# Final norm tail: squares of the last feature tile moved to the root row buffer, one spread bank instead of two, scaling from SBUF, and the last output store split

A Trainium2 kernel in raw Bass, reviewed for correctness before it was run.

## The reference

~~~python
import math
import jax, jax.numpy as jnp
from jax import lax
import numpy as np
D_MODEL = 1024
BATCH = 1
SEQ = 512
DEPTH = 1
DEC_BATCH = 1
DEC_SEQ = 64
PAST_LEN = 512
CHUNK = 64
HEAD_DIM = 64
A_HEADS = 8
A_KV_HEADS = 2
A_GROUP = A_HEADS // A_KV_HEADS
WINDOW = 128
WIN_CHUNKS = WINDOW // CHUNK
B_HEADS = 4
D_FF = 2816
ROPE_THETA = 10000.0
RMS_EPS = 1e-6
Q_BLOCK = 128
A_Q_COLS = A_HEADS * HEAD_DIM
A_KV_COLS = A_KV_HEADS * HEAD_DIM
B_QK_COLS = 2 * B_HEADS * HEAD_DIM
B_V_COLS = B_HEADS * 2 * HEAD_DIM
IN_COLS = A_Q_COLS + 2 * A_KV_COLS + 2 * B_QK_COLS + B_V_COLS
MIX_WIDTH = A_Q_COLS + B_V_COLS
SCALE = HEAD_DIM ** -0.5
NEG = -1e30
kernel_name = "hybrid_swa_sink_diff_attn_macaron_step"
def rmsnorm(x, g):
    xf = x.astype(jnp.float32)
    y = xf * lax.rsqrt(jnp.mean(xf * xf, axis=-1, keepdims=True) + RMS_EPS)
    return (y * g.astype(jnp.float32)).astype(x.dtype)
def swiglu(x, wg, wu, wd):
    return (jax.nn.silu(x @ wg) * (x @ wu)) @ wd
def rope(x, pos):
    half = HEAD_DIM // 2
    inv = ROPE_THETA ** (-jnp.arange(half, dtype=jnp.float32) / half)
    ang = pos.astype(jnp.float32)[:, None] * inv[None, :]
    cos, sin = jnp.cos(ang)[:, None, :], jnp.sin(ang)[:, None, :]
    xf = x.astype(jnp.float32)
    x1, x2 = xf[..., :half], xf[..., half:]
    return jnp.concatenate([x1 * cos - x2 * sin, x2 * cos + x1 * sin], axis=-1).astype(x.dtype)
def sink_softmax(s, sink):
    m = jnp.maximum(jnp.max(s, axis=-1, keepdims=True), sink)
    p = jnp.exp(s - m)
    return p / (jnp.sum(p, axis=-1, keepdims=True) + jnp.exp(sink - m))
def swa_prompt(q, k, v, sinks):
    b, s = q.shape[:2]
    nc = s // CHUNK
    qc = q.reshape(b, nc, CHUNK, A_KV_HEADS, A_GROUP, HEAD_DIM)
    def band(t):
        tc = t.reshape(b, nc, CHUNK, A_KV_HEADS, HEAD_DIM)
        tp = jnp.pad(tc, ((0, 0), (WIN_CHUNKS, 0), (0, 0), (0, 0), (0, 0)))
        return jnp.concatenate([tp[:, j:j + nc] for j in range(WIN_CHUNKS + 1)], axis=2)
    kb, vb = band(k), band(v)
    key_chunk = jnp.arange(nc)[:, None] - WIN_CHUNKS + jnp.arange(WIN_CHUNKS + 1)[None, :]
    valid = jnp.repeat(key_chunk >= 0, CHUNK, axis=1)
    sc = jnp.einsum('bcqkgd,bcskd->bckgqs', qc, kb, preferred_element_type=jnp.float32) * SCALE
    sc = jnp.where(valid[None, :, None, None, None, :], sc, NEG)
    p = sink_softmax(sc, sinks.astype(jnp.float32).reshape(1, 1, A_KV_HEADS, A_GROUP, 1, 1))
    o = jnp.einsum('bckgqs,bcskd->bcqkgd', p.astype(v.dtype), vb)
    return o.reshape(b, s, A_Q_COLS)
def swa_sample(q, k_all, v_all, sinks):
    b, t = q.shape[:2]
    sc = jnp.einsum('btkgd,bskd->bkgts', q, k_all, preferred_element_type=jnp.float32) * SCALE
    p = sink_softmax(sc, sinks.astype(jnp.float32).reshape(1, A_KV_HEADS, A_GROUP, 1, 1))
    o = jnp.einsum('bkgts,bskd->btkgd', p.astype(v_all.dtype), v_all)
    return o.reshape(b, t, A_Q_COLS)
def diff_weights(sc, lam):
    p = jax.nn.softmax(sc, axis=-1)
    p = p.reshape(p.shape[0], B_HEADS, 2, p.shape[2], p.shape[3])
    return p[:, :, 0] - lam * p[:, :, 1]
def diff_prompt(q, k, v, lam):
    b, s = q.shape[:2]
    nq = s // Q_BLOCK
    qb = q.reshape(b, nq, Q_BLOCK, 2 * B_HEADS, HEAD_DIM).transpose(1, 0, 2, 3, 4)
    key_chunk = jnp.arange(s) // CHUNK
    def one_block(args):
        qblk, i = args
        q_chunk = (i * Q_BLOCK + jnp.arange(Q_BLOCK)) // CHUNK
        sc = jnp.einsum('bqnd,bsnd->bnqs', qblk, k, preferred_element_type=jnp.float32) * SCALE
        sc = jnp.where(key_chunk[None, :] <= q_chunk[:, None], sc, NEG)
        a = diff_weights(sc, lam)
        return jnp.einsum('bhqs,bshe->bqhe', a.astype(v.dtype), v)
    o = lax.map(one_block, (qb, jnp.arange(nq)))
    return o.transpose(1, 0, 2, 3, 4).reshape(b, s, B_HEADS, 2 * HEAD_DIM)
def diff_sample(q, k_all, v_all, lam):
    sc = jnp.einsum('btnd,bsnd->bnts', q, k_all, preferred_element_type=jnp.float32) * SCALE
    a = diff_weights(sc, lam)
    return jnp.einsum('bhts,bshe->bthe', a.astype(v_all.dtype), v_all)
def layer(x, pos, cache, lp, lam_init):
    (g_ffn1, w1g, w1u, w1d, g_mix, w_in, sinks, lq1, lk1, lq2, lk2,
     g_subln, w_out, g_ffn2, w2g, w2u, w2d) = lp
    b, s = x.shape[:2]
    h = x + 0.5 * swiglu(rmsnorm(x, g_ffn1), w1g, w1u, w1d)
    u = rmsnorm(h, g_mix)
    proj = u @ w_in
    cuts = [int(c) for c in np.cumsum([A_Q_COLS, A_KV_COLS, A_KV_COLS, B_QK_COLS, B_QK_COLS])]
    qa, ka, va, qb, kb, vb = jnp.split(proj, cuts, axis=-1)
    qa = rope(qa.reshape(b, s, A_HEADS, HEAD_DIM), pos).reshape(b, s, A_KV_HEADS, A_GROUP, HEAD_DIM)
    ka = rope(ka.reshape(b, s, A_KV_HEADS, HEAD_DIM), pos)
    va = va.reshape(b, s, A_KV_HEADS, HEAD_DIM)
    qb = rope(qb.reshape(b, s, 2 * B_HEADS, HEAD_DIM), pos)
    kb = rope(kb.reshape(b, s, 2 * B_HEADS, HEAD_DIM), pos)
    vb = vb.reshape(b, s, B_HEADS, 2 * HEAD_DIM)
    lq1f, lk1f = lq1.astype(jnp.float32), lk1.astype(jnp.float32)
    lq2f, lk2f = lq2.astype(jnp.float32), lk2.astype(jnp.float32)
    lam = jnp.exp(jnp.sum(lq1f * lk1f)) - jnp.exp(jnp.sum(lq2f * lk2f)) + lam_init
    if cache is None:
        oa = swa_prompt(qa, ka, va, sinks)
        ob = diff_prompt(qb, kb, vb, lam)
        keep = min(WINDOW, s)
        new = (ka[:, s - keep:], va[:, s - keep:], kb, vb)
    else:
        ca_k, ca_v, cb_k, cb_v = cache
        keep = ca_k.shape[1]
        ka_all = jnp.concatenate([ca_k, ka], axis=1)
        va_all = jnp.concatenate([ca_v, va], axis=1)
        oa = swa_sample(qa, ka_all, va_all, sinks)
        ob = diff_sample(qb, jnp.concatenate([cb_k, kb], axis=1), jnp.concatenate([cb_v, vb], axis=1), lam)
        new = (ka_all[:, -keep:], va_all[:, -keep:], kb, vb)
    ob = (rmsnorm(ob, g_subln) * (1.0 - lam_init)).reshape(b, s, B_V_COLS)
    h = h + jnp.concatenate([oa, ob], axis=-1) @ w_out
    h = h + 0.5 * swiglu(rmsnorm(h, g_ffn2), w2g, w2u, w2d)
    return h, new
def setup_inputs(seed: int = 0) -> dict:
    key = jax.random.key(seed)
    ks = jax.random.split(key, 24)
    nrm = jax.random.normal
    a_cache = min(WINDOW, PAST_LEN)
    return {
        "x_prompt": nrm(ks[0], (BATCH, SEQ, D_MODEL), jnp.float32),
        "x_sample": nrm(ks[1], (DEC_BATCH, DEC_SEQ, D_MODEL), jnp.float32),
        "cache_a_k": nrm(ks[2], (DEPTH, DEC_BATCH, a_cache, A_KV_HEADS, HEAD_DIM), jnp.float32),
        "cache_a_v": nrm(ks[3], (DEPTH, DEC_BATCH, a_cache, A_KV_HEADS, HEAD_DIM), jnp.float32),
        "cache_b_k": nrm(ks[4], (DEPTH, DEC_BATCH, PAST_LEN, 2 * B_HEADS, HEAD_DIM), jnp.float32),
        "cache_b_v": nrm(ks[5], (DEPTH, DEC_BATCH, PAST_LEN, B_HEADS, 2 * HEAD_DIM), jnp.float32),
        "ffn1_norm": 1.0 + 0.02 * nrm(ks[6], (DEPTH, D_MODEL), jnp.float32),
        "ffn1_w_gate": nrm(ks[7], (DEPTH, D_MODEL, D_FF), jnp.float32) * D_MODEL ** -0.5,
        "ffn1_w_up": nrm(ks[8], (DEPTH, D_MODEL, D_FF), jnp.float32) * D_MODEL ** -0.5,
        "ffn1_w_down": nrm(ks[9], (DEPTH, D_FF, D_MODEL), jnp.float32) * D_FF ** -0.5,
        "mix_norm": 1.0 + 0.02 * nrm(ks[10], (DEPTH, D_MODEL), jnp.float32),
        "w_in": nrm(ks[11], (DEPTH, D_MODEL, IN_COLS), jnp.float32) * D_MODEL ** -0.5,
        "attn_sinks": 0.5 * nrm(ks[12], (DEPTH, A_HEADS), jnp.float32),
        "lambda_q1": 0.1 * nrm(ks[13], (DEPTH, HEAD_DIM), jnp.float32),
        "lambda_k1": 0.1 * nrm(ks[14], (DEPTH, HEAD_DIM), jnp.float32),
        "lambda_q2": 0.1 * nrm(ks[15], (DEPTH, HEAD_DIM), jnp.float32),
        "lambda_k2": 0.1 * nrm(ks[16], (DEPTH, HEAD_DIM), jnp.float32),
        "subln_norm": 1.0 + 0.02 * nrm(ks[17], (DEPTH, 2 * HEAD_DIM), jnp.float32),
        "w_out": nrm(ks[18], (DEPTH, MIX_WIDTH, D_MODEL), jnp.float32) * MIX_WIDTH ** -0.5,
        "ffn2_norm": 1.0 + 0.02 * nrm(ks[19], (DEPTH, D_MODEL), jnp.float32),
        "ffn2_w_gate": nrm(ks[20], (DEPTH, D_MODEL, D_FF), jnp.float32) * D_MODEL ** -0.5,
        "ffn2_w_up": nrm(ks[21], (DEPTH, D_MODEL, D_FF), jnp.float32) * D_MODEL ** -0.5,
        "ffn2_w_down": nrm(ks[22], (DEPTH, D_FF, D_MODEL), jnp.float32) * D_FF ** -0.5,
        "final_norm": 1.0 + 0.02 * nrm(ks[23], (D_MODEL,), jnp.float32),
    }
def reference(x_prompt, x_sample, cache_a_k, cache_a_v, cache_b_k, cache_b_v,
              ffn1_norm, ffn1_w_gate, ffn1_w_up, ffn1_w_down, mix_norm, w_in, attn_sinks,
              lambda_q1, lambda_k1, lambda_q2, lambda_k2, subln_norm, w_out,
              ffn2_norm, ffn2_w_gate, ffn2_w_up, ffn2_w_down, final_norm):
    past = cache_b_k.shape[2]
    pos_p = jnp.arange(x_prompt.shape[1])
    pos_s = past + jnp.arange(x_sample.shape[1])
    hp, hs = x_prompt, x_sample
    new_p, new_s = [], []
    for l in range(DEPTH):
        lp = (ffn1_norm[l], ffn1_w_gate[l], ffn1_w_up[l], ffn1_w_down[l], mix_norm[l], w_in[l],
              attn_sinks[l], lambda_q1[l], lambda_k1[l], lambda_q2[l], lambda_k2[l], subln_norm[l],
              w_out[l], ffn2_norm[l], ffn2_w_gate[l], ffn2_w_up[l], ffn2_w_down[l])
        lam_init = 0.8 - 0.6 * math.exp(-0.3 * l)
        hp, sp = layer(hp, pos_p, None, lp, lam_init)
        hs, ss = layer(hs, pos_s, (cache_a_k[l], cache_a_v[l], cache_b_k[l], cache_b_v[l]), lp, lam_init)
        new_p.append(sp)
        new_s.append(ss)
    y_prompt = rmsnorm(hp, final_norm)
    y_sample = rmsnorm(hs, final_norm)
    new_a_k_prompt = jnp.stack([t[0] for t in new_p])
    new_a_v_prompt = jnp.stack([t[1] for t in new_p])
    new_b_k_prompt = jnp.stack([t[2] for t in new_p])
    new_b_v_prompt = jnp.stack([t[3] for t in new_p])
    new_a_k_sample = jnp.stack([t[0] for t in new_s])
    new_a_v_sample = jnp.stack([t[1] for t in new_s])
    new_b_k_sample = jnp.stack([t[2] for t in new_s])
    new_b_v_sample = jnp.stack([t[3] for t in new_s])
    return (y_prompt, y_sample, new_a_k_prompt, new_a_v_prompt, new_b_k_prompt, new_b_v_prompt,
            new_a_k_sample, new_a_v_sample, new_b_k_sample, new_b_v_sample)
_drawn_inputs = setup_inputs
def setup_inputs(seed=0):
    import zlib
    import numpy as np
    out = dict(_drawn_inputs(seed))
    spreads = {}
    factors = {'ffn1_norm': 5.35,
     'mix_norm': 2.901,
     'attn_sinks': 64.0,
     'lambda_k1': 3.125,
     'lambda_k2': 2.813,
     'subln_norm': 40.203,
     'ffn2_norm': 23.699,
     'final_norm': 24.406,
     'cache_b_k': 8.0,
     'cache_b_v': 8.0}
    for name, (base, spread) in spreads.items():
        noise = np.random.default_rng([zlib.crc32(name.encode()), seed]).standard_normal(out[name].shape)
        drawn = base * np.exp(spread * noise) if base else spread * noise
        out[name] = __import__('jax').numpy.asarray(drawn.astype(out[name].dtype))
    for name, factor in factors.items():
        out[name] = (out[name] * factor).astype(out[name].dtype)
    return out
~~~

## The kernel before

This version passed the check below.

Parts that the change does not touch are left out, as marked.

~~~python
import concourse.bass as bass
import numpy as np
from concourse import mybir
from contextlib import ExitStack
FP32 = mybir.dt.float32
FP32R = mybir.dt.float32r
ALU = mybir.AluOpType
ACT = mybir.ActivationFunctionType
AX = mybir.AxisListType
P = 128
D_MODEL, D_FF = 1024, 2816
SEQ, DEC = 512, 64
TOK = SEQ + DEC
HALF = TOK // 2
HALF_TILES = -(-HALF // 128)
CHUNK, HEAD = 64, 64
PAST, A_PAST = 512, 128
KD = D_MODEL // P
KF = D_FF // P
PLAIN = 5
PAIRED = 8
TAIL_FROM = 2 * PAIRED
TAIL = KF - TAIL_FROM
KH = KD // 2
PAIRS = 4
B_HEADS = 4
SEQ_TILES = SEQ // P
TOK_TILES = SEQ_TILES + 1
V_COLS = 640
V_HALF = V_COLS // 2
V_K = KD // 2
RAW_SLOTS, BIG_SLOTS = 3, 2
RAW_SMALL, RAW_BIG = 1280, 1536
RAW_WIDTH = 4608
PART = KH * P
PARTS = 7
H_TILES = PAIRED // 2 * PARTS // 2
X_AT = H_TILES - KD
EPS = 1e-6
NEG = -1e30
SCALE = HEAD ** -0.5
LAM_INIT = 0.2
BANK = 512
TILES = ["ka", "qa0", "qa1", "qa2", "qa3"] + [f"{n}b{h}" for h in range(B_HEADS) for n in "kq"]
LEAD = 2
FILL_START = (3, 3)
FILL = ((0, 1), (1, 3), (0, 0), (3, 1), (0, 3), (2, 0), (1, 0), (1, 0), (1, 0), (1, 3), (1, 1), (1, 0), (1, 0), (1, 1), (5, 0), (3, 0), (1, 0), (4, 0), (0, 0), (4, 1), (0, 3), (0, 5), (3, 0), (0, 4), (3, 1), (0, 3), (0, 5), (5, 0), (0, 1), (2, 3), (1, 2), (0, 2), (4, 0), (0, 0), (3, 1), (0, 2), (1, 1), (2, 2), (4, 0), (2, 14))
ACT_SPLITS = (0, 3, 0, 2, 1, 2, 3, 2, 0, 2, 1, 0, 0, 1, 3, 4)
DVE_SPLITS = (1, 8, 7, 9, 0, 9, 3, 3, 2, 4, 6, 0, 9, 6, 4, 8)
ACT_ROOTS = (1, 0, 0, 0)
DVE_ROOTS = (1, 0, 1, 0)
ROOT_ROUNDS = (1, 1, 1, 4)
HEAD_ROUNDS = (2, 5, 3, 6)
EARLY_FIRST = 2
SCORES_FIRST = (5, 15, 16, 19, 24, 27, 29)
V_BLOCKS = 4
PERIODS = [("st", f) for f in range(PLAIN, PAIRED + 1)] + [("sd", 0, e) for e in range(KH)]
PERIODS += [("st", f) for f in range(PAIRED + 1, TAIL_FROM + 1)] + [("sd", 1, e) for e in range(KH)]
PERIODS += [("st", f) for f in range(TAIL_FROM + 1, KF)] + [("sd", 2, e) for e in range(KH - 1)]
N_PERIODS = len(PERIODS)
PERIOD_AT = {k: p for p, k in enumerate(PERIODS)}
BRIDGE = PERIOD_AT[("sd", 2, 0)]
SDS = sum(k[0] == "sd" for k in PERIODS)
ORDER = [KD - 2] + list(range(KD - 2)) + [KD - 1]
FINISHED = {BRIDGE: (0,), BRIDGE + 1: (1, 2), BRIDGE + 2: (3, 4)}
DOWN_SPLIT = 4
LATE = 2048
# ... lines 68 to 71 left out
FIRST_TILES = 2
FIRST_BLOCKS = [("qk", b) for b in range(FIRST_TILES)] + [("v", c) for c in range(V_BLOCKS)]
# ... lines 74 to 119 left out
LOAD, GROUP, UNIT, LANDING, ROOM = make_counts()
# ... lines 121 to 124 left out
H_EVENTS = [("B", 1), ("A", 1), ("A", 3), ("B", 3)]
# ... lines 126 to 134 left out
SPLIT_X, SPLIT_Y, SPLIT_Z = 0, 2176, 1024
SPLIT_LAST = 2560
GENERIC = FIRST_BLOCKS + [("qk", b) for b in range(FIRST_TILES, len(TILES))]
GENERIC += [(half, p) for half in ("oa", "ob") for p in range(KH)] + [("gu", 1, 0, 0), ("gu", 1, 0, 1), ("gu", 1, 1, 0)]
THREE_FROM = len(FIRST_BLOCKS)
# ... lines 140 to 163 left out
FILLERS = [(b, k) for b in range(len(TILES) + KH) for k in range(KD)]
LAST_FILLER = len(TILES) + KH
OA_FROM, OB_FROM = len(TILES) * KD, len(FILLERS)
# ... lines 167 to 171 left out
WARM_UP = 30
SPREAD_AT = 2
Y_GP = 2
# ... lines 175 to 237 left out
UNITS, ROUNDS, EVENTS = make_schedule()
# ... lines 239 to 267 left out
ACT_EVENTS = with_roots(with_splits(ACT_SPLITS), ACT_ROOTS)
DVE_EVENTS = with_roots(with_splits(DVE_SPLITS), DVE_ROOTS)
# ... lines 270 to 272 left out
def hybrid_step(nc, a, o):
    stack = ExitStack()
    with stack:
        def sb(name, shape, dt=FP32, where=stack):
            return where.enter_context(nc.sbuf_tensor(name, shape, dt))
        def sem(name):
            return stack.enter_context(nc.semaphore(name))
# ... lines 280 to 282 left out
        w_lo = sb("w_lo", [P, PARTS * PART], FP32R)
        rrow = sb("rrow", [P, TOK])
        side = sb("side", [P, 8, HALF])
        ones = sb("ones", [P, P])
        ident = sb("ident", [P, P])
        r_col = sb("r_col", [P, 2, 8])
        eps = sb("eps", [P, 1])
        gains = sb("gains", [P, 4, KD])
        with ExitStack() as ffn_mem:
# ... lines 292 to 296 left out
            gate = sb("gate", [P, TOK], FP32, ffn_mem)
        sq, ssq, h_even, up = (side[:, 2 * n:2 * n + 2, :].rearrange("p t n -> p (t n)") for n in range(4))
        pair_hi, pair_lo = (h.rearrange("p s (t n) -> p (s t) n", t=2) for h in (h_hi, h_lo))
        snaps = comb[:, 1]
# ... lines 301 to 309 left out
        with ExitStack() as att_mem:
# ... lines 311 to 322 left out
            q_b = am("q_b", [P, 2, SEQ])
            probs_t = am("probs_t", [P, 2, BANK])
            o_b = am("o_b", [P, 2, TOK_TILES, P])
            sq_o = am("sq_o", [P, TOK_TILES, P])
            k_a = am("k_a", [P, SEQ])
            q_diag = am("q_diag", [P, 2, P])
            k_all_a = am("k_all_a", [P, A_PAST + DEC])
            v_past_a = am("v_past_a", [P, P])
            small = am("small", [P, 16 + 4 + 1 + 4 * HEAD])
            ident2 = am("ident2", [P, DEC])
            diag = am("diag", [P, DEC])
            st = am("st", [P, 2, 8, 4])
            ss_o = am("ss_o", [P, 5, 2, 8])
            lam = am("lam", [P, 27])
            mix_lo = am("mix_lo", [P, KD, TOK], FP32R)
        turned, rope_x = ssq, sq
        sink_p = small[:, 0:16].rearrange("p (t n) -> p t n", t=PAIRS)
        sink_s = small[:, 16:20]
        gsub = small[:, 20:21]
        lvec = small[:, 21:21 + 4 * HEAD].rearrange("p (n d) -> p n d", n=4)
        acc = stack.enter_context(nc.psum_tensor("acc", [P, 8, BANK], FP32))
        NORM_BANK, FINAL_BANK, SPREAD_BANK, COPY_BANK = 6, 0, 2, 4
        x_in = [sem(f"x_in{i}") for i in range(KD // 2)]
        gains_in = sem("gains_in")
        consts_in = sem("consts_in")
        ident_in = sem("ident_in")
        col_done = sem("col_done")
        diag_ready = sem("diag_ready")
        spread = sem("spread")
        cache_in = sem("cache_in")
        raw_in = [sem(f"raw_in{s}") for s in range(RAW_SLOTS + BIG_SLOTS)]
        down_in = sem("down_in")
        parts_in = [sem(f"parts_in{s}") for s in range(BIG_SLOTS)]
        raw_sum = [sem(f"raw_sum{s}") for s in range(BIG_SLOTS)]
        hi_ready = sem("hi_ready")
        split_ready = sem("split_ready")
        block_used = sem("block_used")
        sum_ready = sem("sum_ready")
        comb_ready = sem("comb_ready")
        chi_ready = sem("chi_ready")
        c_ready = sem("c_ready")
        snapped = sem("snapped")
        c21_out = sem("c21_out")
# ... lines 366 to 373 left out
        sq_ready = sem("sq_ready")
        ssq_added = sem("ssq_added")
        uhi_ready = sem("uhi_ready")
        u_ready = sem("u_ready")
# ... lines 378 to 430 left out
        T_BANK, O_BANK = 6, 7
        OUT_BANK = (2, 0, 4, 6, 0, 2, 4, 6)
        V_BANK = [2, 3, 0, 4, 5]
        V_SUM_BANK, TOK_SUM_BANK = 4, 2
        A_BANK, B_BANK, C_BANK = (0, 4), (1, 5), (2, 6)
        PRODUCTS = ((A_BANK, 0, B11), (C_BANK, 3, Q5), (A_BANK, 4, Q6), (B_BANK, 1, B21), (A_BANK, 5, Q7),
# ... lines 437 to 474 left out
        DOWN_BANK = (3, 7)
# ... lines 476 to 518 left out
        def _(sp):
# ... lines 520 to 554 left out
            for i in range(KD // 2):
                sp.dma_start(res[:, 2 * i:2 * i + 2, :], a["x"][:, 2 * i:2 * i + 2, :]).then_inc(x_in[i], 16)
                if i == 0:
                    load_gate_up(0, 0, 0)
# ... lines 559 to 588 left out
                    sp.dma_start(o["ak_s"], k_all_a[:, DEC:A_PAST + DEC]).then_inc(kv_stored, 16)
                    sp.dma_start(o["av_p"], v_new[:, SEQ_TILES - 1, 0:P]).then_inc(kv_stored, 16)
                    sp.dma_start(o["av_s"][0:DEC, :], v_past_a[DEC:A_PAST, :]).then_inc(kv_stored, 16)
                    sp.dma_start(o["av_s"][DEC:A_PAST, :], v_new[0:DEC, SEQ_TILES, 0:P]).then_inc(kv_stored, 16)
                    sp.dma_start(o["bv_p"], v_new[:, 0:SEQ_TILES, P:V_COLS]).then_inc(kv_stored, 16)
                    sp.dma_start(o["bv_s"], v_new[0:DEC, SEQ_TILES, P:V_COLS]).then_inc(kv_stored, 16)
                if b >= 8 and b % 2 == 0:
                    h = (b - 8) // 2
                    sp.wait_ge(rope_done, TILES.index(f"kb{h}") + 1)
                    sp.dma_start(o["bk_p"][h], k_b[:, h % 2, :]).then_inc(k_stored[h], 16)
            for i in range(2 * KH):
                load_block((("oa", "ob")[i // KH], i % KH), a["w_out"][i], KD * P)
                if i == 2:
                    sp.wait_ge(rope_done, len(TILES))
                    h = B_HEADS - 1
                    sp.dma_start(o["bk_p"][h], k_b[:, h % 2, :]).then_inc(k_stored[h], 16)
                    sp.dma_start(o["bk_s"], k_all_b[:, :, PAST:PAST + DEC]).then_inc(bs_stored, 16)
            load_ffn(1)
            for t in range(2):
                tok = slice(t * HALF, (t + 1) * HALF)
                for d in range(Y_GP, KD, 2):
                    sp.wait_ge(y_ready, (KD - Y_GP) * t + d - Y_GP + 2)
                    sp.dma_start(o["y"][:, d:d + 2, tok], res[:, d:d + 2, tok]).then_inc(y_stored, 16)
                    if d == KD - 4:
                        sp.wait_ge(y_gp, Y_GP * (t + 1))
                        sp.dma_start(o["y"][:, 0:Y_GP, tok], res[:, 0:Y_GP, tok]).then_inc(y_stored, 16)
            sp.wait_ge(y_stored, 16 * 2 * (1 + (KD - Y_GP) // 2))
            sp.wait_ge(kv_stored, KV_STORES)
            sp.wait_ge(bs_stored, 16)
            for h in range(B_HEADS):
                sp.wait_ge(k_stored[h], 16)
        @block.tensor
        def _(pe):
            def block_ready(key):
                pe.wait_ge(split_ready, GROUP[key] + 1)
            def feature_products(bank, base, k_in_block, hi, lo, k, first, last, token_halves=(0, 1)):
                col = base + k_in_block * P
                for n, (w_part, x_part) in enumerate(((w_hi, hi), (w_hi, lo), (w_lo, hi))):
                    for t in token_halves:
                        m = nc.tensor.matmul(acc[:, bank + t, 0:HALF], w_part[:, col:col + P],
                                             x_part[:, k, t * HALF:(t + 1) * HALF],
                                             start=first and n == 0, stop=last and n == 2)
                return m
            def token_sums(norm, bank):
                pe.wait_ge(ssq_added, KD * (norm + 1))
                for tt in range(TOK_TILES):
                    n_tok = P if tt < SEQ_TILES else DEC
                    m = nc.tensor.matmul(acc[0:n_tok, bank, tt:tt + 1], ssq[:, tt * P:tt * P + n_tok], ones[:, 0:1],
                                         start=True, stop=True)
                m.then_inc(sum_done, 1)
            def spread_roots(norm, bank):
                pe.wait_ge(diag_ready, norm + 1)
                for t in range(2):
                    m = nc.tensor.matmul(acc[:, bank + t, 0:HALF], ones[:], sq[:, t * HALF:(t + 1) * HALF],
                                         start=True, stop=True)
                m.then_inc(spread, 1)
            def gate_up_block(ffn, f, part, steps=range(KD)):
                key = ("gu", ffn, f, part)
# ... lines 647 to 655 left out
                for k in steps:
                    if f == 0 and part == 0:
                        pe.wait_ge(u_ready, norms_u(2 * ffn) + k + 1)
                    if f == 0 and (part, k) == (1, KD - 2 + (ffn == 0)):
                        token_sums(2 * ffn, NORM_BANK)
                    if f == 1 and part == 0 and k == SPREAD_AT:
                        spread_roots(2 * ffn, NORM_BANK)
                    m = feature_products(bank, split_base(key), k, h_hi, h_lo, X_AT + k, k == 0, k == KD - 1)
                    if f == PLAIN - 1 and part == 1 and k == 0:
# ... lines 665 to 681 left out
            def period_products(ffn, p):
                key = period_key(ffn, p)
                group, snaps = GROUP[key], 4 * (N_PERIODS * ffn + p)
                for n, (banks, c, slot) in enumerate(PRODUCTS):
# ... lines 686 to 689 left out
                    for k in range(k_tiles(p)):
# ... lines 691 to 705 left out
                        for e, (w_part, x_part) in enumerate(((w_hi, x_hi), (w_hi, x_lo), (w_lo, x_hi))):
                            m = nc.tensor.matmul(acc[:, banks[side_of(p)], 0:HALF], w_part[:, col:col + P],
                                                 x_part, start=n in (P1, P5, P2) and k == 0 and e == 0,
                                                 stop=k == k_tiles(p) - 1 and e == 2, skip_group_check=True)
                    m.then_inc(block_used, 1)
            def down_products(ffn, d, k, token_halves=(0, 1)):
# ... lines 712 to 714 left out
                for n, (w_part, x_part) in enumerate(((hi, pair_hi), (hi, pair_lo), (lo, pair_hi))):
                    for t in token_halves:
                        at = pair_slot(f, B21) + t if f % 2 else pair_slot(f, B11) + t
                        m = nc.tensor.matmul(acc[:, DOWN_BANK[t], 0:HALF], w_part[:, col:col + P], x_part[:, at, :],
                                             start=k == 0 and n == 0, stop=k == TAIL - 1 and n == 2)
                return m
# ... lines 721 to 747 left out
                            wait_down(1, KD - 1, k)
                        elif k == TAIL - 2:
                            final_sums(0)
                        m = down_products(1, KD - 1, k, (t,))
                    m.then_inc(last_half, 1)
                final_spread(0)
                final_sums(1)
                final_spread(1)
            def wait_sds(ffn_no):
                pe.wait_ge(d_first, SDS * (ffn_no + 1))
                pe.wait_ge(d_second, SDS * (ffn_no + 1))
            def final_sums(t):
                if t == 0:
                    wait_sds(1)
                    pe.wait_ge(ssq_added, KD * 4 - 1)
                pe.wait_ge(last_sq, t + 1)
                for tt in range(HALF_TILES):
                    n_tok = min(P, HALF - tt * P)
                    tok = slice(t * HALF + tt * P, t * HALF + tt * P + n_tok)
                    nc.tensor.matmul(acc[0:n_tok, FINAL_BANK + t, tt:tt + 1], ssq[:, tok], ones[:, 0:1],
                                     start=True, stop=False)
                    m = nc.tensor.matmul(acc[0:n_tok, FINAL_BANK + t, tt:tt + 1], sq[:, tok], ones[:, 0:1],
                                         start=False, stop=True)
                m.then_inc(sum_done, 1)
            def final_spread(t):
                pe.wait_ge(diag_ready, 4 + t)
                for bank in (COPY_BANK, SPREAD_BANK):
                    m = nc.tensor.matmul(acc[:, bank + t, 0:HALF], ones[:], sq[:, t * HALF:(t + 1) * HALF],
                                         start=True, stop=True)
                    m.then_inc(spread, 1)
            pe.wait_ge(set_up, 1)
            for _ in range(WARM_UP):
                nc.tensor.matmul(acc[:, NORM_BANK, 0:P], ones[:], ones[:], start=True, stop=True)
            ffn(0)
            down_block(0, KD - 1)
            def tile_step(b, k):
                if k == 0:
                    block_ready(("qk", b))
                    if b == 1:
                        pe.wait_ge(res_ready, DOWNS)
                    elif b == 2:
                        pe.wait_ge(v_out, TOK_TILES + V_BANK.index(0) + 1)
                    elif b > 2:
                        pe.wait_ge(x_out, b)
                if b == 0:
                    pe.wait_ge(u_ready, norms_u(1) + k + 1)
                    if k == 0:
                        wait_sds(0)
                d = ORDER[k] if b == 0 else k
                m = feature_products(tile_bank(b), split_base(("qk", b)), d, u_hi, u_lo, d, k == 0, k == KD - 1)
                if k == KD - 1:
# ... lines 799 to 806 left out
            for c in range(2):
                for kc in range(2):
                    key = ("v", 2 * c + kc)
                    block_ready(key)
                    for tt in range(TOK_TILES):
                        n_tok = P if tt < SEQ_TILES else DEC
                        if kc == 0:
                            if c == 1:
# ... lines 815 to 819 left out
                        for k in range(V_K):
                            kg = V_K * kc + k
                            tok = slice(tt * P, tt * P + n_tok)
                            for n, (x_part, w_part) in enumerate(((u_hi, w_hi), (u_hi, w_lo), (u_lo, w_hi))):
                                m = nc.tensor.matmul(
                                    acc[0:n_tok, V_BANK[tt], 0:V_HALF], x_part[:, kg, tok],
                                    w_part[:, split_base(key) + k * V_HALF:split_base(key) + (k + 1) * V_HALF],
                                    start=kg == 0 and n == 0, stop=kg == KD - 1 and n == 2)
# ... lines 828 to 994 left out
        def _(act):
            def hi_cols(cols, src, key, n_used):
                act.wait_ge(raw_in[LANDING[key][0]], LANDING[key][1])
                if n_used:
                    act.wait_ge(block_used, n_used)
                nc.scalar.activation(cols, src, ACT.Copy).then_inc(hi_ready, 1)
            def hi_block(key):
                base, width = split_base(key), block_width(key)
# ... lines 1003 to 1007 left out
            def hi_loaded_sums(ffn, p):
                slot, count = LANDING[period_key(ffn, p)]
                act.wait_ge(raw_sum[slot - RAW_SLOTS], count)
                act.wait_ge(block_used, former_used(ffn, p, P7))
                nc.scalar.activation(parts_of(w_hi, P5, P7 - P5, p), loaded_of(ffn, p), ACT.Copy).then_inc(hi_ready, 1)
            def hi_sums(ffn, p):
                act.wait_ge(sum_ready, 2 * (N_PERIODS * ffn + p) + 2)
                act.wait_ge(block_used, former_used(ffn, p, P3))
                nc.scalar.activation(parts_of(w_hi, P6, P3 - P6, p), w_sum[:, :, 0:width(p)], ACT.Copy).then_inc(hi_ready, 1)
            def hi_a1(ffn, p):
                hi_cols(parts_of(w_hi, P1, P2 - P1, p), raw_of(ffn, p)[:, 1:3, :], period_key(ffn, p),
# ... lines 1019 to 1022 left out
            def hi_down(ffn, d, part):
                act.wait_ge(down_in, 32 * (2 * ffn + d - (KD - 2) + 1))
                act.wait_ge(block_used, UNIT[("st", ffn, KF - 1)] + ((DOWN_SPLIT, TAIL)[part] if d == KD - 2 else PARTS))
                nc.scalar.activation(down_cols(down_halves(d)[0], d, part), down_src(part), ACT.Copy).then_inc(hi_ready, 1)
            def square(d):
                if d >= 2:
                    act.wait_ge(ssq_added, d - 1)
                nc.scalar.activation((sq, up)[d % 2][:], res[:, d, :], ACT.Square).then_inc(sq_ready, 1)
            def rms(norm, bank):
                act.wait_ge(sum_done, norm + 1)
# ... lines 1033 to 1036 left out
            def row_of_roots(norm, bank):
                act.wait_ge(spread, norm + 1)
                nc.scalar.activation(rrow[:, :].rearrange("p (t n) -> p t n", t=2), acc[:, bank:bank + 2, 0:HALF],
                                     ACT.Copy).then_inc(r_ready, 1)
            def u_hi_part(norm, d):
                nc.scalar.activation((u_hi[:, d, :] if norm == 1 else h_hi[:, X_AT + d, :]), res[:, d, :], ACT.Copy,
# ... lines 1043 to 1058 left out
            def pair_hi_b(ffn_no, f):
# ... lines 1060 to 1064 left out
                at = pair_slot(f, B21)
                nc.scalar.activation(pair_hi[:, at:at + 2, :], side[:, 6:8, :], ACT.Copy).then_inc(hhi_ready, 1)
            def pair_hi_a(ffn_no, f):
                act.wait_ge(q_ready, KF // 2 * ffn_no + f // 2 + 1)
                at, n = pair_slot(f, Q5), a_parts(f)
                nc.scalar.activation(pair_hi[:, at:at + n, :], side[:, 0:n, :], ACT.Copy).then_inc(hhi_ready, 1)
            def pair_hi_e(ffn_no, f):
                act.wait_ge(h_full, KF * ffn_no + f + 1)
                at = pair_slot(f, B11)
                nc.scalar.activation(pair_hi[:, at:at + 2, :], side[:, 4:6, :], ACT.Copy).then_inc(hhi_ready, 1)
            def comb_hi(ffn_no, j):
                act.wait_ge(comb_ready, KH * ffn_no + j + 1)
                b = comb[:, j % 2]
                nc.scalar.activation(c_hi[:, j, 0, :], b[:, 0, :], ACT.Copy)
                nc.scalar.activation(c_hi[:, j, 1:PARTS, :], b[:, 2:PARTS + 1, :], ACT.Copy).then_inc(chi_ready, 1)
            def plain_gate_up(ffn_no, f):
                if f == 0:
# ... lines 1082 to 1196 left out
            def residual_next(norm, d, count):
                act.wait_ge(res_ready, count + d + 1)
                act.wait_ge(ssq_added, KD * norm + d)
                u_hi_part(norm, d)
                nc.scalar.activation(sq[:], res[:, d, :], ACT.Square).then_inc(sq_ready, 1)
            def wait_finished(ffn_no, i):
                d = ORDER[i]
# ... lines 1204 to 1215 left out
            def next_square(ffn_no, i):
# ... lines 1217 to 1220 left out
                else:
                    act.wait_ge(ssq_added, KD * norm + i - 1)
                nc.scalar.activation((sq, h_even)[i % 2], res[:, ORDER[i], :], ACT.Square).then_inc(sq_ready, 1)
            def ffn(ffn_no):
                for f in range(PLAIN):
# ... lines 1226 to 1243 left out
            for c in range(2):
                for kc in range(2):
# ... lines 1246 to 1252 left out
                    if kc == 1:
                        for tt in range(TOK_TILES):
# ... lines 1255 to 1261 left out
                            nc.scalar.activation(v_new[0:n_tok, tt, c * V_HALF:(c + 1) * V_HALF],
                                                 acc[0:n_tok, V_BANK[tt], 0:V_HALF], ACT.Copy,
                                                 scale=r_col[0:n_tok, 1, tt:tt + 1]).then_inc(v_out, 1)
            def exps(n):
                kind, t, i = UNITS[n]
# ... lines 1267 to 1311 left out
            def outputs(r):
# ... lines 1313 to 1316 left out
                if kind[0] == "B":
                    act.wait_ge(o_done, r + 1)
                    if kind == "Bs":
                        if t >= 2:
                            act.wait_ge(ob_turned, t - 1)
                        nc.scalar.activation(o_b[0:DEC, t % 2, SEQ_TILES, :], acc[0:DEC, O_BANK, 0:P],
                                             ACT.Copy).then_inc(o_copied, 1)
                    else:
                        nc.scalar.activation(o_b[:, t % 2, 0:SEQ_TILES, :],
                                             acc[:, O_BANK, :].rearrange("p (t n) -> p t n", t=SEQ_TILES),
                                             ACT.Copy).then_inc(o_copied, 1)
                    act.wait_ge(o_copied, copy_count[n])
                    if t:
                        act.wait_ge(ss_ready, t)
                    rows, tt = (slice(0, DEC), slice(SEQ_TILES, TOK_TILES)) if kind == "Bs" else \
                               (slice(0, P), slice(0, SEQ_TILES))
                    nc.scalar.activation(sq_o[rows, tt, :], o_b[rows, t % 2, tt, :],
                                         ACT.Square).then_inc(o_squared, 1)
            def root(n):
                h = UNITS[n][1]
# ... lines 1337 to 1342 left out
            def mix_hi_b(n):
# ... lines 1344 to 1346 left out
                bank = pair(n)
                nc.scalar.activation(mix_hi[:, PAIRS + h, 0:SEQ], acc[:, bank, :], ACT.Copy, scale=lam[:, 6:7])
                nc.scalar.activation(mix_hi[:, PAIRS + h, SEQ:TOK], acc[:, bank + 1, 0:DEC], ACT.Copy,
                                     scale=lam[:, 6:7]).then_inc(mixhi_ready, 1)
            for event in ACT_EVENTS:
                if event[0] == "W":
                    hi_block(GENERIC[V_BLOCKS + event[1]])
                elif event[0] == "S":
                    exps(event[1])
                elif event[0] == "T":
                    copy_turned(event[1])
                elif event[0] == "O":
                    outputs(event[1])
                elif event[0] == "R":
                    root(event[1])
                elif event[0] == "L":
                    mix_hi_b(event[1])
            act.wait_ge(kv_stored, KV_STORES)
            for d in range(KD):
                if d % 2 == 0 and d:
                    hi_block(two_on(("ob", d // 2)))
                residual_next(2, d, DOWNS)
            ffn(1)
            for d in range(Y_GP):
                nc.scalar.activation((gate, up)[d][:], res[:, d, :], ACT.Copy,
                                     scale=gains[:, 3, d:d + 1]).then_inc(y_scaled, 1)
            for t in range(2):
                tok = slice(t * HALF, (t + 1) * HALF)
                act.wait_ge(res_ready, DOWNS_BEFORE[1] + DOWNS + t)
                if t == 0:
                    act.wait_ge(ssq_added, 4 * KD - 1)
                nc.scalar.activation(sq[:, tok], res[:, KD - 1, tok], ACT.Square).then_inc(last_sq, 1)
                act.wait_ge(sum_done, SUMS_BEFORE[3] + 1 + t)
                full = HALF_TILES - 1
                nc.scalar.activation(r_col[:, 0, 0:full], acc[:, FINAL_BANK + t, 0:full], ACT.Sqrt,
                                     scale=1.0 / D_MODEL, bias=eps[:, 0:1])
                left = HALF - full * P
                nc.scalar.activation(r_col[0:left, 0, full:full + 1], acc[0:left, FINAL_BANK + t, full:full + 1],
                                     ACT.Sqrt, scale=1.0 / D_MODEL, bias=eps[0:left, 0:1]).then_inc(rms_done, 1)
                act.wait_ge(spread, 4 + 2 * t)
                nc.scalar.activation(rrow[:, tok], acc[:, COPY_BANK + t, 0:HALF], ACT.Copy).then_inc(final_r, 1)
        @block.vector
        def _(dve):
            chain = [0]
            def then(ins):
                chain[0] += 1
                ins.then_inc(dv, 1)
                dve.wait_ge(dv, chain[0])
            def lo_cols(cols, src, hi, group):
                dve.wait_ge(hi_ready, group + 1)
                return nc.vector.tensor_tensor(cols, src, hi.bitcast(FP32), ALU.subtract).then_inc(split_ready, 1)
            def lo_block(key):
                base, width = split_base(key), block_width(key)
                lo_cols(w_lo[:, base:base + width], raw[:, raw_at(key):raw_at(key) + width],
                        w_hi[:, base:base + width], GROUP[key])
            def lo_a1(ffn, p):
                lo_cols(parts_of(w_lo, P1, P2 - P1, p), raw_of(ffn, p)[:, 1:3, :], parts_of(w_hi, P1, P2 - P1, p),
                        GROUP[period_key(ffn, p)])
            def lo_loaded_sums(ffn, p):
                lo_cols(parts_of(w_lo, P5, P7 - P5, p), loaded_of(ffn, p), parts_of(w_hi, P5, P7 - P5, p),
                        GROUP[period_key(ffn, p)] + 1)
            def lo_sums(ffn, p):
# ... lines 1409 to 1430 left out
            def u_lo_part(norm, d):
                hi, lo = (u_hi[:, d, :], u_lo[:, d, :]) if norm == 1 else (h_hi[:, X_AT + d, :], h_lo[:, X_AT + d, :])
                nc.vector.scalar_tensor_tensor(out=lo, in0=res[:, d, :], scalar=gains[:, norm, d:d + 1],
                                               in1=hi.bitcast(FP32), op0=ALU.mult,
                                               op1=ALU.subtract).then_inc(u_ready, 1)
            nc.vector.memset(ones[:], 1.0).then_inc(set_up, 1)
            nc.vector.memset(eps[:], EPS).then_inc(set_up, 1)
            nc.vector.memset(r_col[:], 1.0).then_inc(set_up, 1)
# ... lines 1439 to 1444 left out
            dve.wait_ge(sq_ready, 2)
            nc.vector.tensor_tensor(ssq[:], sq[:], up[:], ALU.add).then_inc(ssq_added, 2)
            for d in range(2, KD):
                dve.wait_ge(sq_ready, d + 1)
                dve.wait_ge(ssq_added, d)
                nc.vector.tensor_tensor(ssq[:], ssq[:], (sq, up)[d % 2][:], ALU.add).then_inc(ssq_added, 1)
            def halves(t):
                return t.rearrange("p (t n) -> p t n", t=2)
# ... lines 1453 to 1845 left out
            def half_output(p, half):
# ... lines 1847 to 1850 left out
                d = 2 * p + half
                nc.vector.tensor_tensor(halves(res[:, d, :]), acc[:, 0:2, 0:HALF], halves(res[:, d, :]),
                                        ALU.add).then_inc(oa_added, 1)
            for event in DVE_EVENTS:
# ... lines 1855 to 1872 left out
            for d in range(KD):
# ... lines 1874 to 1879 left out
                bank = OUT_BANK[d]
                nc.vector.tensor_tensor(halves(res[:, d, :]), acc[:, bank:bank + 2, 0:HALF], halves(res[:, d, :]),
                                        ALU.add).then_inc(res_ready, 1)
                next_u(2, d)
# ... lines 1884 to 1886 left out
            ffn(1)
            def last_output(t):
                tok = slice(t * HALF, (t + 1) * HALF)
                dve.wait_ge(last_half, t + 1)
                nc.vector.scalar_tensor_tensor(out=res[:, KD - 1, tok], in0=acc[:, DOWN_BANK[t], 0:HALF], scalar=0.5,
                                               in1=res[:, KD - 1, tok], op0=ALU.mult, op1=ALU.add).then_inc(res_ready, 1)
            def last_roots(t):
                full = HALF_TILES - 1
                left = HALF - full * P
                dve.wait_ge(rms_done, NORMS_BEFORE[1] + 2 + t)
                nc.vector.reciprocal(r_col[:, 1, 0:full], r_col[:, 0, 0:full]).then_inc(col_done, 1)
                nc.vector.reciprocal(r_col[0:left, 1, full:full + 1], r_col[0:left, 0, full:full + 1]).then_inc(col_done, 1)
                dve.wait_ge(col_done, 2 * (4 + t))
                for tt in range(HALF_TILES):
                    n_tok = min(P, HALF - tt * P)
                    at = t * HALF + tt * P
                    m = nc.vector.tensor_scalar(sq[:, at:at + n_tok], ident[:, 0:n_tok], r_col[:, 1, tt:tt + 1], None, ALU.mult)
                m.then_inc(diag_ready, 1)
            def scaled(t, d):
                tok = slice(t * HALF, (t + 1) * HALF)
                nc.vector.scalar_tensor_tensor(out=res[:, d, tok], in0=res[:, d, tok], scalar=gains[:, 3, d:d + 1],
                                               in1=acc[:, SPREAD_BANK + t, 0:HALF], op0=ALU.mult,
                                               op1=ALU.mult).then_inc(y_ready, 1)
            last_output(0)
            last_roots(0)
            last_output(1)
            dve.wait_ge(spread, 5)
            dve.wait_ge(res_ready, DOWNS_BEFORE[1] + DOWNS + 1)
            for d in range(Y_GP, KD - 2):
                scaled(0, d)
            last_roots(1)
            for d in range(KD - 2, KD):
                scaled(0, d)
            dve.wait_ge(spread, 7)
            for d in range(Y_GP, KD):
                scaled(1, d)
        @block.gpsimd
        def _(gp):
            steps = [0]
            def then(ins):
                steps[0] += 1
                ins.then_inc(gp_step, 1)
                gp.wait_ge(gp_step, steps[0])
            def clear_sums(norm):
                nc.gpsimd.memset(ssq[:], 0.0).then_inc(ssq_zero, 1)
                gp.wait_ge(ssq_zero, norm)
            def sums(norm):
                gp.wait_ge(sum_done, SUMS_BEFORE[norm])
                if norm != 2:
                    gp.wait_ge(h_ready, h_count(norm // 2, "A", KF - 1))
                clear_sums(norm)
                for d in range(KD - 1 if norm == 3 else KD):
                    gp.wait_ge(sq_ready, KD * norm + d + 1)
                    gp.wait_ge(ssq_added, KD * norm + d)
                    square = h_even if norm != 2 and d % 2 else sq
                    nc.gpsimd.tensor_tensor(ssq[:], ssq[:], square, ALU.add).then_inc(ssq_added, 1)
            def add_weights(ffn):
                for p in range(N_PERIODS):
# ... lines 1945 to 1956 left out
            for c in range(2):
                nc.gpsimd.tensor_tensor(trig[:, c, :], trig[:, c, :], rrow[:], ALU.mult).then_inc(trig_ready, 1)
            gp.wait_ge(trig_ready, 2)
            gp.wait_ge(zeroed, 1)
# ... lines 1961 to 1997 left out
            sums(3)
            gp.wait_ge(y_scaled, Y_GP)
            for part in range(2):
                gp.wait_ge(final_r, part + 1)
                tok = slice(part * HALF, (part + 1) * HALF)
                for d in range(Y_GP):
                    nc.gpsimd.tensor_tensor(res[:, d, tok], (gate, up)[d][:, tok], rrow[:, tok],
                                            ALU.mult).then_inc(y_gp, 1)
KV_STORES = 16 * 7
ONE_LATER = tuple(f for f in range(PLAIN, KF - 1, 2) if f not in (PAIRED - 1, TAIL_FROM - 1))
def a_parts(f):
    return 4 if f == KF - 1 else 6 if f > TAIL_FROM else 5
NORMS_BEFORE = (0, 2)
SUMS_BEFORE = (0, 1, 2, 3)
DOWNS = 2
DOWNS_BEFORE = (0, DOWNS + KD)
last_round = {u: r for r, (u, _) in enumerate(ROUNDS)}
units_bs = [n for n, u in enumerate(UNITS) if u[0] == "Bs"]
HEAD_ORDER = np.concatenate([np.arange(0, 16), np.arange(32, 48), np.arange(16, 32), np.arange(48, 64)])
def kernel(**inputs):
# ... lines 2018 to 2064 left out
    dims = np.tile(HEAD_ORDER, 2)
# ... lines 2066 to 2069 left out
    sink_s = np.concatenate([np.tile(sinks[0:4], (HEAD, 1)), np.tile(sinks[4:8], (HEAD, 1))], axis=0)
    lam = np.concatenate([x[n][0] for n in ("lambda_q1", "lambda_k1", "lambda_q2", "lambda_k2")])[None]
    small = np.concatenate([np.tile(sink_p, (P, 1)), sink_s, x["subln_norm"][0][:, None], np.tile(lam, (P, 1))], axis=1)
# ... lines 2073 to 2093 left out
    a = {k: nc.dram_tensor(f"in_{k}", v.shape, mybir.dt.from_np(v.dtype), kind="ExternalInput").ap()
         for k, v in arrays.items()}
    o = {k: nc.dram_tensor(f"out_{k}", s, FP32, kind="ExternalOutput").ap() for k, s in outs.items()}
# ... lines 2097 to 2112 left out
~~~

## The change

The change shortens the tail after the second feed-forward block. The squares of the last residual tile go into `rrow` instead of `sq`, so ScalarE no longer waits for GpSimd to finish with `sq` and can square the second token half before copying the first half's root row. TensorE spreads the roots once per half into `SPREAD_BANK`, ScalarE copies that bank into `rrow`, and both VectorE and GpSimd scale from `rrow`. The last pair of output tiles is stored as two single-tile DMAs, so the first can leave while the second is being scaled.

~~~diff
--- before.py
+++ after.py
@@ -340,9 +340,9 @@
         sink_s = small[:, 16:20]
         gsub = small[:, 20:21]
         lvec = small[:, 21:21 + 4 * HEAD].rearrange("p (n d) -> p n d", n=4)
         acc = stack.enter_context(nc.psum_tensor("acc", [P, 8, BANK], FP32))
-        NORM_BANK, FINAL_BANK, SPREAD_BANK, COPY_BANK = 6, 0, 2, 4
+        NORM_BANK, FINAL_BANK, SPREAD_BANK = 6, 0, 2
         x_in = [sem(f"x_in{i}") for i in range(KD // 2)]
         gains_in = sem("gains_in")
         consts_in = sem("consts_in")
         ident_in = sem("ident_in")
@@ -606,14 +606,19 @@
             load_ffn(1)
             for t in range(2):
                 tok = slice(t * HALF, (t + 1) * HALF)
                 for d in range(Y_GP, KD, 2):
+                    if t and d == KD - 2:
+                        for e in range(d, KD):
+                            sp.wait_ge(y_ready, (KD - Y_GP) * t + e - Y_GP + 1)
+                            sp.dma_start(o["y"][:, e, tok], res[:, e, tok]).then_inc(y_stored, 16)
+                        continue
                     sp.wait_ge(y_ready, (KD - Y_GP) * t + d - Y_GP + 2)
                     sp.dma_start(o["y"][:, d:d + 2, tok], res[:, d:d + 2, tok]).then_inc(y_stored, 16)
                     if d == KD - 4:
                         sp.wait_ge(y_gp, Y_GP * (t + 1))
                         sp.dma_start(o["y"][:, 0:Y_GP, tok], res[:, 0:Y_GP, tok]).then_inc(y_stored, 16)
-            sp.wait_ge(y_stored, 16 * 2 * (1 + (KD - Y_GP) // 2))
+            sp.wait_ge(y_stored, 16 * (1 + 2 * (1 + (KD - Y_GP) // 2)))
             sp.wait_ge(kv_stored, KV_STORES)
             sp.wait_ge(bs_stored, 16)
             for h in range(B_HEADS):
                 sp.wait_ge(k_stored[h], 16)
@@ -765,17 +770,15 @@
                     n_tok = min(P, HALF - tt * P)
                     tok = slice(t * HALF + tt * P, t * HALF + tt * P + n_tok)
                     nc.tensor.matmul(acc[0:n_tok, FINAL_BANK + t, tt:tt + 1], ssq[:, tok], ones[:, 0:1],
                                      start=True, stop=False)
-                    m = nc.tensor.matmul(acc[0:n_tok, FINAL_BANK + t, tt:tt + 1], sq[:, tok], ones[:, 0:1],
+                    m = nc.tensor.matmul(acc[0:n_tok, FINAL_BANK + t, tt:tt + 1], rrow[:, tok], ones[:, 0:1],
                                          start=False, stop=True)
                 m.then_inc(sum_done, 1)
             def final_spread(t):
                 pe.wait_ge(diag_ready, 4 + t)
-                for bank in (COPY_BANK, SPREAD_BANK):
-                    m = nc.tensor.matmul(acc[:, bank + t, 0:HALF], ones[:], sq[:, t * HALF:(t + 1) * HALF],
-                                         start=True, stop=True)
-                    m.then_inc(spread, 1)
+                nc.tensor.matmul(acc[:, SPREAD_BANK + t, 0:HALF], ones[:], sq[:, t * HALF:(t + 1) * HALF],
+                                 start=True, stop=True).then_inc(spread, 1)
             pe.wait_ge(set_up, 1)
             for _ in range(WARM_UP):
                 nc.tensor.matmul(acc[:, NORM_BANK, 0:P], ones[:], ones[:], start=True, stop=True)
             ffn(0)
@@ -1369,23 +1372,30 @@
             ffn(1)
             for d in range(Y_GP):
                 nc.scalar.activation((gate, up)[d][:], res[:, d, :], ACT.Copy,
                                      scale=gains[:, 3, d:d + 1]).then_inc(y_scaled, 1)
-            for t in range(2):
+            def last_square(t):
                 tok = slice(t * HALF, (t + 1) * HALF)
                 act.wait_ge(res_ready, DOWNS_BEFORE[1] + DOWNS + t)
-                if t == 0:
-                    act.wait_ge(ssq_added, 4 * KD - 1)
-                nc.scalar.activation(sq[:, tok], res[:, KD - 1, tok], ACT.Square).then_inc(last_sq, 1)
+                nc.scalar.activation(rrow[:, tok], res[:, KD - 1, tok], ACT.Square).then_inc(last_sq, 1)
+            def last_rms(t):
                 act.wait_ge(sum_done, SUMS_BEFORE[3] + 1 + t)
                 full = HALF_TILES - 1
                 nc.scalar.activation(r_col[:, 0, 0:full], acc[:, FINAL_BANK + t, 0:full], ACT.Sqrt,
                                      scale=1.0 / D_MODEL, bias=eps[:, 0:1])
                 left = HALF - full * P
                 nc.scalar.activation(r_col[0:left, 0, full:full + 1], acc[0:left, FINAL_BANK + t, full:full + 1],
                                      ACT.Sqrt, scale=1.0 / D_MODEL, bias=eps[0:left, 0:1]).then_inc(rms_done, 1)
-                act.wait_ge(spread, 4 + 2 * t)
-                nc.scalar.activation(rrow[:, tok], acc[:, COPY_BANK + t, 0:HALF], ACT.Copy).then_inc(final_r, 1)
+            def last_row(t):
+                tok = slice(t * HALF, (t + 1) * HALF)
+                act.wait_ge(spread, 4 + t)
+                nc.scalar.activation(rrow[:, tok], acc[:, SPREAD_BANK + t, 0:HALF], ACT.Copy).then_inc(final_r, 1)
+            last_square(0)
+            last_rms(0)
+            last_square(1)
+            last_row(0)
+            last_rms(1)
+            last_row(1)
         @block.vector
         def _(dve):
             chain = [0]
             def then(ins):
@@ -1904,21 +1914,21 @@
                 m.then_inc(diag_ready, 1)
             def scaled(t, d):
                 tok = slice(t * HALF, (t + 1) * HALF)
                 nc.vector.scalar_tensor_tensor(out=res[:, d, tok], in0=res[:, d, tok], scalar=gains[:, 3, d:d + 1],
-                                               in1=acc[:, SPREAD_BANK + t, 0:HALF], op0=ALU.mult,
+                                               in1=rrow[:, tok], op0=ALU.mult,
                                                op1=ALU.mult).then_inc(y_ready, 1)
             last_output(0)
             last_roots(0)
             last_output(1)
-            dve.wait_ge(spread, 5)
+            dve.wait_ge(final_r, 1)
             dve.wait_ge(res_ready, DOWNS_BEFORE[1] + DOWNS + 1)
             for d in range(Y_GP, KD - 2):
                 scaled(0, d)
             last_roots(1)
             for d in range(KD - 2, KD):
                 scaled(0, d)
-            dve.wait_ge(spread, 7)
+            dve.wait_ge(final_r, 2)
             for d in range(Y_GP, KD):
                 scaled(1, d)
         @block.gpsimd
         def _(gp):
~~~

## The check

The check is the build for the chip, then a run in the instruction-level simulator with its race detector on. The run must end, and the outputs must be finite and agree with the reference within bounds. The ways it can end:

A. it passes
B. a data race: two accesses to the same memory (SBUF, PSUM or DRAM) that nothing orders, a PSUM bank conflict among them
C. a semaphore race: a wait that different increments can meet, or an increment or clear that is not ordered with a wait and can change what the wait sees
D. deadlock or hang: instructions wait on each other for ever, whether the build finds the cycle, the simulator stops, or the run times out
E. NaN or inf turns up in an output or on the way
F. wrong values: finite, but they differ from the reference by more than the check allows
G. a read of memory that was never written or still holds another tile's data, or an access out of bounds
H. the build refuses the kernel: no space, an operand or instruction that the hardware rules do not allow, or a check of the builder such as low-precision accumulation
I. the chip stops the program with an error

## The review, before the run

**`rrow`, first reuse.** `last_square(t)` now writes `rrow[:, tok]`, which held the norm-2 root row. ScalarE waits `res_ready >= DOWNS_BEFORE[1] + DOWNS + t`, which is 12 and 13. FFN 0 gives 2 increments, the output projection gives 8, and tile KD-2 of FFN 1 gives 1. So 12 and 13 are exactly `last_output(0)` and `last_output(1)`.
- `last_output(0)` follows `last_half`, so TensorE has consumed the first token half of every h tile by then, and any scaling by the old row fed those tiles. VectorE is also past `ffn(1)`.
- The dropped wait `ssq_added >= 4 * KD - 1` protected `sq` from GpSimd's last add. `rrow` is not an operand of that add.

**`rrow`, second reuse.** TensorE reads the squares in `final_sums(t)` after `last_sq >= t + 1`. `last_row(t)` overwrites them only after ScalarE has waited for `sum_done` in `last_rms(t)` and for `spread >= 4 + t`. In TensorE order, `final_sums(t)` precedes `final_spread(t)`. While `last_row(0)` writes columns 0–287, `final_sums(1)` reads 288–575, which is disjoint.

**`rrow` readers.** `scaled(0, ·)` follows `final_r >= 1` and `scaled(1, ·)` follows `final_r >= 2`. GpSimd waits `part + 1`. No write to the same half follows.

**`sq`.** The next writer after GpSimd's sums is now VectorE's diagonal in `last_roots`. The order is `ssq_added` 31, then the wait in `final_sums(0)`, `sum_done`, `last_rms`, `rms_done`, and VectorE. This closes although ScalarE no longer waits on `ssq_added`. `last_roots(1)` writes the other half from the one `final_spread(0)` reads.

**`spread` counts.** Three norms give 3. The final spreads now give 4 and 5, and the only tail waits are `4 + t`. The old waits for 5 and 7 on VectorE are replaced by `final_r`. `diag_ready` still runs 4, 5.

**Deadlock.** ScalarE runs square 0, rms 0, square 1, row 0, rms 1, row 1.
- Square 1 needs `last_output(1)`, which VectorE runs before its `final_r` wait.
- `last_output(1)` needs `last_half` 2, which TensorE gives before `final_spread(0)`.
- `last_roots(0)` needs only rms 0, which precedes square 1.
- `final_sums(1)` needs square 1, and `last_roots(1)` needs rms 1, which comes after row 0. No cycle is left.

**`r_col`.** `last_rms(1)` overwrites column set 0 after row 0 has waited for `spread` 4. That lies behind `diag_ready` 4 and so behind the reciprocals of half 0.

**PSUM.** Sums use banks 0 and 1, spreads use 2 and 3, and `DOWN_BANK` is (3, 7). Bank 3 is read by `last_output(0)` long before `final_spread(1)`, which waits `diag_ready` 5. ScalarE is now the only reader of the spread banks, so merging the copies leaves no bank shared by two readers. The Trainium skill's PSUM page counts even two engines reading one bank and quadrant as a collision; VectorE reading `rrow` avoids it.

**`res` in place.** `scaled(t, KD - 1)` overwrites what `last_square(t)` read. `final_r` `t + 1` is later in ScalarE order, and the earlier squares are covered too.

**Stores.** Half 0 makes 4 stores and half 1 makes 5, so 9 × 16 = 144. The wait is `16 * (1 + 2 * (1 + 3))` = 144. For half 1 the split waits are 6 + 6 - 2 + 1 = 11 and 12, which match `scaled(1, 6)` and `scaled(1, 7)`. The single-tile slices are [128, 288] on both sides.

**Types and numerics.** `rrow`, `sq` and `ones` are all FP32, so the accumulating pair in `final_sums` keeps its types. The root is a plain copy of the same spread. All `scaled` operands start at partition 0. Every element of `rrow` and `sq` that is read has been written.

**Least trusted place.** The first write to `rrow` in `last_square(0)` deserves the least trust, because its former readers in `ffn(1)` are in omitted lines. An omitted use of `COPY_BANK` would also stop the build, but both visible uses were removed.

Chances: A 93%, B 3%, C 0.5%, D 1%, E 0.3%, F 0.8%, G 0.4%, H 0.8%, I 0.2%.

Forecast: A

## The result

The version passed the check. It also gave the right result on a Trainium2 chip.

## An earlier try

An earlier version of this change failed with a data race:

~~~text
PsumBankConflict: PSUM bank conflict (core 0): DVE READ(acc) and the earlier Activation READ(acc) both use PSUM bank 2, partitions 0-31, and nothing orders them: the earlier instruction is Activation instruction #888 and engine DVE is only synchronized with Activation instructions through #886. Two engines may not access one 2048-byte PSUM bank within the same 32-partition quadrant at the same time, reads included and whether or not their bytes overlap (here partitions 0-127 on Activation and 0-127 on DVE): the bank is one single-ported RAM per partition and the hardware does not arbitrate. On trn2 the NEFF runs to completion and NRT reports TRAINIUM_NC_ERROR_TYPE_PSUM_COLLISION (NRT_EXEC_COMPLETED_WITH_ERR, code 1004), a colliding read can return corrupted data and a colliding Activation or DVE write is mostly dropped; measured for every pairing of a PE write, an Activation read or write and a DVE read or write in one block, clean across quadrants and across banks. Order the two with a semaphore wait, or put them on different banks. (neuron-cc's scheduler fences such pairs, in a pass concourse does not run; Tile serializes the accesses to each PSUM bank.)
[cut]
~~~

From that version to this one:

~~~diff
--- before.py
+++ after.py
@@ -1909,31 +1909,31 @@
                 dve.wait_ge(col_done, 2 * (4 + t))
                 for tt in range(HALF_TILES):
                     n_tok = min(P, HALF - tt * P)
                     at = t * HALF + tt * P
                     m = nc.vector.tensor_scalar(sq[:, at:at + n_tok], ident[:, 0:n_tok], r_col[:, 1, tt:tt + 1], None, ALU.mult)
                 m.then_inc(diag_ready, 1)
             def scaled(t, d):
                 tok = slice(t * HALF, (t + 1) * HALF)
                 nc.vector.scalar_tensor_tensor(out=res[:, d, tok], in0=res[:, d, tok], scalar=gains[:, 3, d:d + 1],
-                                               in1=acc[:, SPREAD_BANK + t, 0:HALF], op0=ALU.mult,
+                                               in1=rrow[:, tok], op0=ALU.mult,
                                                op1=ALU.mult).then_inc(y_ready, 1)
             last_output(0)
             last_roots(0)
             last_output(1)
-            dve.wait_ge(spread, 4)
+            dve.wait_ge(final_r, 1)
             dve.wait_ge(res_ready, DOWNS_BEFORE[1] + DOWNS + 1)
             for d in range(Y_GP, KD - 2):
                 scaled(0, d)
             last_roots(1)
             for d in range(KD - 2, KD):
                 scaled(0, d)
-            dve.wait_ge(spread, 5)
+            dve.wait_ge(final_r, 2)
             for d in range(Y_GP, KD):
                 scaled(1, d)
         @block.gpsimd
         def _(gp):
             steps = [0]
             def then(ins):
                 steps[0] += 1
                 ins.then_inc(gp_step, 1)
                 gp.wait_ge(gp_step, steps[0])
~~~

## Which parts matter

Each of these was run through the same check:

- the change without its part at lines 610 to 615 (from `sp.wait_ge(y_ready, (KD - Y_GP) * t + d - Y_GP + 2)`) of the kernel before: passed the check

## Why

**The spread bank.** This was the dangerous place, and the earlier try decides it. That version already had one spread bank per half, but VectorE's `scaled` still took `in1` from `acc[:, SPREAD_BANK + t, 0:HALF]`. ScalarE's `last_row` copied the same bank. Both engines waited for `spread`, no wait ordered one read against the other, and the detector reported two reads of PSUM bank 2.

The tool says VectorE was ordered with ScalarE through #886 and collided with #888. That fits the code, as an inference: `last_roots(0)` waits for the second Sqrt of `last_rms(0)`, after which ScalarE runs `last_square(1)` and then `last_row(0)`.

The kernel before was free of this because the two readers had separate banks: ScalarE copied from `COPY_BANK` and VectorE read `SPREAD_BANK`. The passing version keeps one bank but leaves it one reader in this phase. `scaled` reads `in1=rrow[:, tok]` behind `dve.wait_ge(final_r, 1)` and `dve.wait_ge(final_r, 2)`, which `last_row` raises.

**Three contents of `rrow`.** It holds the earlier root row, then squares, then the final root row.
- `last_square(t)` waits for `res_ready` 12 + t. TensorE reads the squares after `last_sq >= t + 1`.
- `last_row(t)` overwrites them after `act.wait_ge(spread, 4 + t)`. TensorE issues `final_spread(t)` after `final_sums(t)`, and ScalarE has also waited for the matching `sum_done`.
- VectorE and GpSimd read afterwards, behind `final_r`.

**`sq` and the dropped wait.** The old code squared into `sq` behind `act.wait_ge(ssq_added, 4 * KD - 1)`. GpSimd makes seven additions there, and the last one (d = 6) reads `sq`. Dropping the wait while still writing `sq` would have left no printed wait between that write and that addition; not run. The new target is `rrow`. VectorE's later diagonal in `sq` is still ordered through `pe.wait_ge(ssq_added, KD * 4 - 1)`, `sum_done` and `rms_done`.

**`spread` values.** Three earlier norms give 3, and each half now adds one increment instead of two. The old threshold of 5 on VectorE would already have hung: the fifth increment comes from `final_spread(1)`, which waits for `diag_ready` 5 from `last_roots(1)`, and VectorE runs that after the wait; 7 is never reached. Neither was run. Here the only tail waits are 4 and 5, on ScalarE.

**No cycle.** On VectorE, `last_output(1)` stands before `dve.wait_ge(final_r, 1)`. On ScalarE, `last_square(1)` stands before `last_row(0)`. So the residual half that `last_square(1)` needs does not wait for ScalarE's own later copy in `last_row(0)`.

**Stores.** Half 0 makes four stores and half 1 makes five, so `y_stored` ends at 9 × 16 = 144, equal to the new final wait. The run without lines 610 to 615 goes back to eight stores and 128, and it also passed. The rest of the change therefore does not need the split. Restoring only the loop would leave 128 against a wait for 144 and hang; not run.

**Not settled.** The readers of the earlier root row in `ffn(1)` lie in omitted lines, and the passing runs, not the printed code, cover them. No timing is shown, so whether the tail became shorter is unknown.

## On a chip

A simulator pass leaves open how the real engines overlap: the Trainium skill's page on PSUM says colliding readers can get wrong data near the edge of the overlap window even without the error being raised. Here a Trainium2 run gave the right result, and the code takes VectorE's read off the spread bank and orders its read of `rrow` by `final_r`, so this pair of readers does not rest on timing.

## The review in hindsight

The forecast of A was right. The deciding step was the PSUM paragraph: it saw that after the merge ScalarE is the only reader of the spread banks, and concluded that "VectorE reading `rrow` avoids it". The earlier try failed exactly where that condition did not hold.

The order of the last two contents of `rrow`, the counts of `spread`, and the sum of 144 for the stores were each closed by a line. It rightly marked the omitted former readers of `rrow` as the weak spot.

One statement was right but thinner than the rest: "Every element of `rrow` and `sq` that is read has been written." The diagonal of the last, 32-token tile multiplies all 128 rows of `r_col[:, 1, 2:3]`, of which the half writes only rows 0–31. The other rows are covered by `nc.vector.memset(r_col[:], 1.0)`. The review did not say so, though the change leaves that code alone.

## What to carry to other kernels

When a change merges two PSUM banks that held the same data, list every engine that reads the merged bank. Two engines that both wait on the producer are not ordered with each other by those waits, and on trn2 reads of one bank and quadrant by two engines at the same time already collide. Possible repairs are one reader that copies to SBUF and signals the others, a wait that orders the readers, or separate banks; with any of them, still check the bank's writers and the reuse of the copy's buffer. When increments per step change, recount every threshold on that semaphore on all engines.
